# A change to a kernel

A Trainium2 kernel in raw Bass. Each change is traced through the code before it is run; then its result is given, and at the end why.

## The inputs

From the reference program:

~~~python
D_MODEL = 1024
BATCH = 1
SEQ = 1024
DEPTH = 1
DEC_BATCH = 8
DEC_SEQ = 8
PAST_LEN = 8192
PAGE_SIZE = 128
W_LRU = D_MODEL
LRU_BLOCKS = 8
LRU_BW = W_LRU // LRU_BLOCKS
CONV_W = 4
RG_C = 8.0
GLA_HEADS = 4
GLA_DK = (D_MODEL // 2) // GLA_HEADS
GLA_DV = D_MODEL // GLA_HEADS
GATE_RANK = 16
GATE_NORM = 16.0
CHUNK = 64
IN_SIZES = [W_LRU, W_LRU, GLA_HEADS * GLA_DK, GLA_HEADS * GLA_DK,
            GLA_HEADS * GLA_DV, GLA_HEADS * GLA_DV, GATE_RANK, 2 * D_MODEL]
N_IN = sum(IN_SIZES)
IN_SPLITS = [int(s) for s in np.cumsum(IN_SIZES)[:-1]]
EPS = 1e-6
kernel_name = "hawk_gla_parallel_gated_step"
_drawn_inputs = setup_inputs
def setup_inputs(seed: int = 0) -> dict:
    key = jax.random.key(seed)
    ks = jax.random.split(key, 24)
    nrm = lambda k_, shape, s: jax.random.normal(k_, shape, jnp.float32) * s
    u = jax.random.uniform(ks[9], (DEPTH, W_LRU), jnp.float32, 0.9, 0.999)
    s = u ** (1.0 / RG_C)
    lam = jnp.log(s) - jnp.log1p(-s)
    return {
        "x_prompt": nrm(ks[0], (BATCH, SEQ, D_MODEL), 1.0),
        "x_sample": nrm(ks[1], (DEC_BATCH, DEC_SEQ, D_MODEL), 1.0),
        "state_lru_h": nrm(ks[2], (DEPTH, DEC_BATCH, W_LRU), 0.5),
        "state_lru_conv": nrm(ks[3], (DEPTH, DEC_BATCH, CONV_W - 1, W_LRU), 1.0),
        "state_gla": nrm(ks[4], (DEPTH, DEC_BATCH, GLA_HEADS, GLA_DK, GLA_DV), 0.5),
        "norm_g": 1.0 + nrm(ks[5], (DEPTH, D_MODEL), 0.01),
        "w_in": nrm(ks[6], (DEPTH, D_MODEL, N_IN), D_MODEL ** -0.5),
        "conv_w": nrm(ks[7], (DEPTH, CONV_W, W_LRU), CONV_W ** -0.5),
        "conv_b": nrm(ks[8], (DEPTH, W_LRU), 0.01),
        "w_r": nrm(ks[10], (DEPTH, LRU_BLOCKS, LRU_BW, LRU_BW), LRU_BW ** -0.5),
        "b_r": nrm(ks[11], (DEPTH, W_LRU), 0.01),
        "w_i": nrm(ks[12], (DEPTH, LRU_BLOCKS, LRU_BW, LRU_BW), LRU_BW ** -0.5),
        "b_i": nrm(ks[13], (DEPTH, W_LRU), 0.01),
        "lam": lam,
        "w_a2": nrm(ks[14], (DEPTH, GATE_RANK, GLA_HEADS * GLA_DK), GATE_RANK ** -0.5),
        "b_a": nrm(ks[15], (DEPTH, GLA_HEADS * GLA_DK), 0.01),
        "gla_norm_g": 1.0 + nrm(ks[16], (DEPTH, GLA_HEADS * GLA_DV), 0.01),
        "w_lru_o": nrm(ks[17], (DEPTH, W_LRU, D_MODEL), W_LRU ** -0.5),
        "w_gla_o": nrm(ks[18], (DEPTH, GLA_HEADS * GLA_DV, D_MODEL), (GLA_HEADS * GLA_DV) ** -0.5),
        "b_merge": nrm(ks[19], (DEPTH, 2 * D_MODEL), 0.01),
        "w_out": nrm(ks[20], (DEPTH, D_MODEL, D_MODEL), D_MODEL ** -0.5),
        "final_norm_g": 1.0 + nrm(ks[21], (D_MODEL,), 0.01),
    }
def setup_inputs(seed=0):
    import zlib
    import numpy as np
    out = dict(_drawn_inputs(seed))
    spreads = {}
    factors = {'norm_g': 3.746,
     'b_r': 38.698,
     'b_i': 26.418,
     'b_a': 24.294,
     'gla_norm_g': 46.607,
     'b_merge': 28.717,
     'final_norm_g': 30.141,
     'conv_b': 3.263}
    for name, (base, spread) in spreads.items():
        noise = np.random.default_rng([zlib.crc32(name.encode()), seed]).standard_normal(out[name].shape)
        drawn = base * np.exp(spread * noise) if base else spread * noise
        out[name] = __import__('jax').numpy.asarray(drawn.astype(out[name].dtype))
    for name, factor in factors.items():
        out[name] = (out[name] * factor).astype(out[name].dtype)
    return out
~~~

## The kernel

This version passes the check below. Parts that the changes do not touch are left out, as marked.

~~~python
import concourse.bass as bass
from concourse import mybir
from contextlib import ExitStack
F32 = mybir.dt.float32
F32R = mybir.dt.float32r
BF16 = mybir.dt.bfloat16
U32 = mybir.dt.uint32
ALU = mybir.AluOpType
ACT = mybir.ActivationFunctionType
P = 128
D = 1024
KT = D // P
SEQ = 1024
# ... lines 14 to 16 left out
PIECE = 364
PIECES = 3
TOK = PIECE * PIECES
# ... lines 20 to 27 left out
NCHUNK = SEQ // CHUNK
TTILES = NCHUNK + 1
# ... lines 30 to 35 left out
COL_X, COL_Z, COL_Q, COL_K, COL_V, COL_ZG = 0, D, 2 * D, 2 * D + 512, 3 * D, 4 * D
# ... lines 37 to 40 left out
R_CONVW, R_CONVB, R_BR, R_BI, R_LAM, R_GN, R_BM, R_BA = 0, 4, 5, 6, 7, 8, 9, 11
R_H0, R_CS = 12, 20
NROW = R_CS + NSEQ * HIST
V_BR, V_BI, V_BMA, V_BMB, V_C, V_NC = range(6)
N_LRU, N_MIXA, N_GLA = 0, 2 * KT, 4 * KT
N_GB = N_GLA + 6 * HEADS
N_YB = N_GB + 8
ONE = 1
STARTS_AT_ONE = ("wa2_lo", "ma_ok", "wo_lo", "r_tanh", "i_tanh", "ga_tanh", "zg_silu", "x_tail", "i_done", "z_silu", "hz_ok",
# ... lines 50 to 65 left out
def build(nc, t, out):
    ctx = ExitStack()
    with ctx:
        base = -(-nc.sbuf_base // 32) * 32
        def at(name, shape, dt, offset):
            return nc.alloc_sbuf_tensor_at(name, shape, dt, offset=base + offset)
        TILE = TOK * 4
# ... lines 73 to 79 left out
        xn = at("xn", [P, 2, KT, TOK], F32R, o_xn)
        raw = at("raw", [P, 2, KT, P], F32, o_raw)
# ... lines 82 to 85 left out
        def take(name, shape, dt, size):
            h = at(name, shape, dt, a[0])
# ... lines 88 to 91 left out
        dvec = take("dvec", [P, KT, 6], F32, KT * 6 * 4)
# ... lines 93 to 112 left out
        def work(name, shape, dt, size):
            h = at(name, shape, dt, w[0])
# ... lines 115 to 119 left out
        tr = work("tr", [P, TOK], F32, TILE)
# ... lines 121 to 123 left out
        tz = work("tz", [P, TOK], F32, TILE)
        sz = work("sz", [P, TOK], F32, TILE)
# ... lines 126 to 130 left out
        xt = at("xt", [P, TTILES, D], F32, o_work)
        ngb = at("ngb", [P, D], F32, o_work + TTILES * D * 4)
        junk0 = at("junk0", [P, D], F32, o_work + (TTILES + 1) * D * 4)
        rows = at("rows", [NROW, D], F32, o_work + (TTILES + 2) * D * 4)
# ... lines 135 to 147 left out
        vv = work("vv", [P, TTILES, DV], F32, TTILES * DV * 4)
        att = work("att", [P, TTILES, P], F32, TTILES * P * 4)
        skeys = at("skeys", [P, NSEQ, P], F32R, w[0])
        kt = work("kt", [P, TOK], F32, TILE)
        kT = work("kT", [P, TTILES, P], F32, TTILES * P * 4)
# ... lines 153 to 162 left out
        assert o_glaconst + 2 * NTOK * 4 <= o_work
        w[0] = o_work
        ms = (whi, wlo)
        xr = work("xr", [P, 2, D], F32, 2 * D * 4)
        yy = work("yy", [P, 2, D], F32, 2 * D * 4)
        fng = work("fng", [P, D], F32, D * 4)
# ... lines 169 to 175 stand in the diff
            return ap.rearrange("p (a b) -> p a b", a=PIECES)
        scratch = nc.dram_tensor("branch_a", (KT, P, TOK), F32, kind="Internal").ap()
        def sem(name):
            return ctx.enter_context(nc.semaphore(name))
        s = {n: sem(n) for n in (
# ... lines 181 to 187 stand in the diff
            "dve_passed", "pe_passed", "sp_passed", "act_passed",
            "alo_in", "alo_hi", "alo_lo", "alo_mm", "alo_first", "alo_ok", "wa2_in", "wa2_hi", "wa2_lo", "att_zero", "c_full", "c_act", "c_dve",
            "g_abs", "g_exp", "g_ln", "g_ok", "b_ok", "q_ok", "k_ok", "lev_d", "lev_e", "lev_qk", "vT_ok",
            "kt_d", "kt_e", "kt_ok", "qb_e", "qb_ok", "dlast_ok", "st_ok", "ktm_ok", "att_step", "st0_in", "st_out", "st0_out",
            "smp_hi", "smp_lo", "smask_ok", "o_sq", "sq_sum", "n_rstd", "zg_tanh", "zg_silu", "o_norm", "og_ok",
# ... lines 193 to 196 left out
        s_raw = [sem(f"raw_in{n}") for n in range(2)]
# ... lines 198 to 220 left out
        w_in = t["w_in"][0].rearrange("(k p) n -> p k n", p=P)
# ... lines 222 to 226 left out
        y_rows = [(out[0][0], n * P, P) for n in range(NCHUNK)] + [(out[1].rearrange("a b d -> (a b) d"), 0, STOK)]
        def store_y(sp, n):
            dst, r0, nr = y_rows[n]
            sp.wait_ge(s["y_ok"], n + 1)
            sp.dma_start(dst[r0:r0 + nr, :], yy[0:nr, n % 2, :]).then_inc(y_out[n % 2], 16)
# ... lines 232 to 239 stand in the diff
            load_x(0)
            load_x(1)
# ... lines 242 to 258 stand in the diff
                sp.dma_start(raw[:, slot], src).then_inc(s_raw[slot], 16)
            def load_gates(i):
                sp.dma_start(graw[:, 0], t["w_r"][0][i]).then_inc(s["g_in"], 16)
                sp.dma_start(graw[:, 1], t["w_i"][0][i]).then_inc(s["g_in"], 16)
            sp.wait_ge(s["x_T"], TTILES)
            load_gates(0)
            sp.dma_start(araw[:, :, :], w_in[:, :, COL_A:COL_A + RANK]).then_inc(s["alo_in"], 16)
            with sp.Fori(1, KT) as i:
                load(2 * i, 0, w_in[:, :, bass.ds(i * P + COL_X, P)])
                load(2 * i + 1, 1, w_in[:, :, bass.ds(i * P + COL_Z, P)])
                sp.wait_ge(s["g_lo"], i)
                load_gates(i)
            load(N_MIXA, 0, w_in[:, :, COL_GA:COL_GA + P])
            with sp.Fori(0, KT - 1) as i:
                load(2 * i + N_MIXA + 1, 1, w_in[:, :, bass.ds(i * P + (COL_GA + P), P)])
                load(2 * i + N_MIXA + 2, 0, w_lo_v[:, :, bass.ds(i * P, P)])
            load(N_MIXA + 2 * KT - 1, 1, w_lo_v[:, :, (KT - 1) * P:D])
            with sp.Fori(0, HEADS) as h:
                for j, (col, step) in enumerate(((COL_Q, P), (COL_K, P), (COL_V, DV), (COL_V + P, DV), (COL_ZG, DV), (COL_ZG + P, DV))):
                    load(6 * h + (N_GLA + j), (N_GLA + j) % 2, w_in[:, :, bass.ds(h * step + col, P)])
            with sp.Fori(0, KT // 2) as i:
                for j in range(2):
                    load(2 * i + (N_GB + j), (N_GB + j) % 2, w_in[:, :, bass.ds(i * 2 * P + (COL_GB + j * P), P)])
            sp.wait_ge(s["ma_out"], 16 * KT)
            with sp.Fori(0, KT // 2) as i:
                for j in range(2):
                    load(2 * i + (N_YB + j), (N_YB + j) % 2, w_go_v[:, :, bass.ds(i * 2 * P + j * P, P)])
                    sp.wait_ge(s["job_done"], N_YB)
                    sp.wait_ge(s["wo_lo"], 2 * i + j + ONE)
                    sp.dma_start(woraw[:, :], t["w_out"][0][bass.ds(i * 2 * P + j * P, P), :]).then_inc(s["wo_in"], 16)
                    sp.wait_ge(merged[j], i + ONE)
                    sp.dma_start(mal[:, j, :], scratch[2 * i + j][:, 0:NTOK]).then_inc(mal_in[j], 16)
            sp.wait_ge(s["job_done"], N_YB + KT)
            sp.dma_start(fng[:, :], t["final_norm_g"].rearrange("(o d) -> o d", o=1).to_broadcast([P, D])).then_inc(s["fng_in"], 16)
            for n in range(TTILES):
                if n >= 2:
                    sp.wait_ge(s["y_res"], n - 1)
                src, r0, nr = x_rows[n]
                sp.dma_start(xr[0:nr, n % 2, :], src[r0:r0 + nr, :]).then_inc(s_xr[n % 2], 16)
                if n >= 1:
                    store_y(sp, n - 1)
            store_y(sp, TTILES - 1)
            for sm, v in ((y_out[0], 16 * 5), (y_out[1], 16 * 4), (s["tails_out"], 64), (s["st_out"], 16 * HEADS + ONE),
                          (s["st0_out"], 16 * HEADS + ONE), (s["ma_out"], 16 * KT)):
                sp.wait_ge(sm, v)
        @block.gpsimd
        def _(pool):
# ... lines 306 to 332 left out
            def lo(i, c):
                pool.wait_ge(s["hi_ok"], 2 * i + (c + 1))
                pool.tensor_tensor(wlo[:, c % 2], raw[:, c % 2], whi[:, c % 2].bitcast(F32), ALU.subtract).then_inc(s["lo_ok"], 1)
            with pool.Fori(0, (N_YB + KT) // 2) as i:
# ... lines 337 to 339 left out
        def _(pe):
# ... lines 341 to 344 left out
            def piece(c, b, mov, j, ks=range(KT)):
                for k in ks:
                    cols = slice(j * PIECE, (j + 1) * PIECE)
                    ins = split_product(ps[:, b + j, 0:PIECE], whi[:, c % 2, k, :], wlo[:, c % 2, k, :],
                                        mov[:, 0, k, cols], mov[:, 1, k, cols], k == 0, k == KT - 1)
                return ins
            def job(i, c, b, mov):
                pe.wait_ge(s["lo_ok"], 2 * i + (c + 1))
                for j in range(PIECES):
                    ins = piece(c, b, mov, j)
# ... lines 355 to 366 stand in the diff
            for n in range(4):
                x_transpose(n)
            pe.wait_ge(s["rows_in"], 16 * 10)
# ... lines 370 to 407 stand in the diff
            with pe.Fori(0, KT - 1) as i:
                pe.wait_ge(s["ga_tanh"], i + ONE)
                job(i, N_MIXA + 1, bankB, xn)
                pe.wait_ge(s["ga_first"], 1)
                pe.wait_ge(s["ma_ok"], i + ONE)
                pe.wait_ge(s["lo_ok"], 2 * i + (N_MIXA + 3))
                for k in range(KT):
                    pe.wait_ge(s["act_lo"], k + 1)
                    piece(N_MIXA + 2, bankA, act_s, 0, range(k, k + 1))
                piece(N_MIXA + 2, bankA, act_s, 1)
                piece(N_MIXA + 2, bankA, act_s, 2).then_inc(s["job_done"], 1)
            pe.wait_ge(s["ga_tanh"], KT - 1 + ONE)
            job(0, N_MIXA + 2 * KT - 1, bankB, act_s)
# ... lines 421 to 426 left out
            for j in range(PIECES):
                for k in range(KT):
                    for r in range(2):
                        ins = pe.matmul(ps[0:2 * RANK, bankA + j, 0:PIECE], aw[:, k, :], xn[:, r, k, j * PIECE:(j + 1) * PIECE],
# ... lines 431 to 434 left out
            with pe.Fori(0, HEADS) as h:
# ... lines 436 to 442 left out
                def diagonal(n):
                    def emit(b):
                        for c in range(4):
                            cols = slice((4 * n + c) * P, (4 * n + c + 1) * P)
                            ins = pe.matmul(ps[:, b, c * P:(c + 1) * P], kb[:, cols], qb[:, cols], start=True, stop=True)
# ... lines 448 to 466 left out
                def transposes(prefix, src, groups):
                    for name in groups:
                        g = "abc".index(name)
                        def emit(b):
                            if g == 2:
                                pe.sem_inc(s["pe_passed"], 1)
                            for n in range(4 * g, min(4 * g + 4, TTILES)):
# ... lines 474 to 493 left out
                def part(c, b, j, ks=range(KT)):
                    ins = piece(N_GLA + c, b, xn, j, ks)
                    if j == PIECES - 1 and ks[-1] == KT - 1:
                        ins.then_inc(s["job_done"], 1)
                def sample_output(b):
                    between = iter(range(2, KT - 1))
                    for d in range(VH):
# ... lines 501 to 503 left out
                        for q in range(NSEQ):
# ... lines 505 to 507 left out
                            if q in (2, 5) or (q == NSEQ - 1 and d == 0):
                                k = next(between)
                                part(5, bankB, 2, range(k, k + 1))
# ... lines 511 to 523 left out
                def start_job(c):
                    pe.wait_ge(s["lo_ok"], 6 * h + (N_GLA + c + 1))
                start_job(0)
                pe.wait_ge(s["zg_silu"], 2 * h + ONE)
                part(0, bankA, 0)
                part(0, bankA, 1)
                pe.wait_ge(s["alo_ok"], PIECES)
                part(0, bankA, 2)
# ... lines 532 to 537 left out
                part(1, bankB, 0)
                gate(2)
                part(1, bankB, 1)
                part(1, bankB, 2)
                start_job(2)
                pe.wait_ge(s["q_ok"], h + 1)
                part(2, bankA, 0)
# ... lines 545 to 547 left out
                part(2, bankA, 1)
                level(0)
                part(2, bankA, 2)
                level(1)
                start_job(3)
                part(3, bankB, 0)
# ... lines 554 to 556 left out
                part(3, bankB, 1, EARLY)
                transposes("vt0", vT, "bc")
                part(3, bankB, 1, LATE)
                level(3)
                part(3, bankB, 2)
                level(4)
                start_job(4)
                part(4, bankA, 0)
                level(5)
                part(4, bankA, 1)
# ... lines 567 to 569 left out
                part(4, bankA, 2, EARLY)
                transposes("vt1", vT, "bc")
                part(4, bankA, 2, LATE)
# ... lines 573 to 576 left out
                part(5, bankB, 0)
                transposes("kT", kt, "bc")
                part(5, bankB, 1, EARLY)
# ... lines 580 to 582 left out
                part(5, bankB, 1, LATE)
                outer(2)
                outer(3)
                part(5, bankB, 2, range(2))
# ... lines 587 to 596 left out
                part(5, bankB, 2, range(KT - 1, KT))
# ... lines 598 to 603 left out
            with pe.Fori(0, KT // 2) as i:
                for j, b in ((0, bankA), (1, bankB)):
                    pe.wait_ge(gb_tanh[j], i + ONE)
                    job(i, N_GB + j, b, xn)
            pe.wait_ge(s["act_lo"], 2 * KT)
            with pe.Fori(0, KT // 2) as i:
                for j, b in ((0, bankA), (1, bankB)):
                    pe.wait_ge(gb_tanh[j], KT // 2 + ONE)
                    pe.wait_ge(merged[j], i + ONE)
                    job(i, N_YB + j, b, act_s)
            pe.wait_ge(s["wo_lo"], KT + ONE)
            pe.wait_ge(merged[0], KT // 2 + ONE)
            def out_part(slot, e, ks):
                b = (bankA, bankB)[slot]
                for k in ks:
# ... lines 619 to 634 left out
            with pe.Fori(1, NCHUNK // 2) as i:
# ... lines 636 to 638 left out
            pe.wait_ge(s["y_res"], NCHUNK - 1)
            out_tile(NCHUNK, 0)
        @block.scalar
        def _(act):
            def hi(i, c):
                act.wait_ge(s_raw[c % 2], 16 * i + 16 * (c // 2 + 1))
# ... lines 645 to 651 stand in the diff
                nr = x_rows[n][2]
                act.wait_ge(s_x[n % 4], 16 * (n // 4 + 1))
                act.activation(junk0[0:nr, :], xt[0:nr, n, :], ACT.Square, accum_out=ssum[0:nr, n:n + 1]).then_inc(s["x_sq"], 1)
                act.wait_ge(s["x_sq"], n + 1)
                act.wait_ge(s["eps_ok"], 1)
# ... lines 657 to 665 stand in the diff
            for n in range(TTILES):
                x_hi(n)
                if n + 2 < TTILES:
# ... lines 669 to 709 stand in the diff
            act.wait_ge(s["hz_ok"], KT + ONE)
            act.wait_ge(s["x_tail"], KT + ONE)
            with act.Fori(0, KT - 2) as i:
                act.activation(act_s[:, 0, i, :], keep[:, i, :], ACT.Copy).then_inc(s["act_hi"], 1)
            act.wait_ge(s["job_done"], N_MIXA + 1)
            act.wait_ge(s["act_lo"], 1)
            act.activation(p3(keep[:, 0, :]), slot3(bankA), ACT.Tanh, scale=0.5, bias=dvec[:, 0, V_BMA:V_BMA + 1]).then_inc(s["ga_first"], 1)
# ... lines 717 to 719 left out
            with act.Fori(0, KT - 1) as i:
                act.wait_ge(s["job_done"], 2 * i + (N_MIXA + 2))
                act.sem_inc(s["act_passed"], 1)
                act.activation(p3(keep[:, i + 1, :]), slot3(bankB), ACT.Tanh, scale=0.5, bias=dvec[:, i + 1, V_BMA:V_BMA + 1]).then_inc(s["ga_tanh"], 1)
                hi(i, N_MIXA + 3)
                act.wait_ge(s["job_done"], 2 * i + (N_MIXA + 3))
                hi(i, N_MIXA + 4)
                act.wait_ge(s["ma_ok"], i + (ONE + 1))
                act.dma_start(scratch[i], keep[:, i, :]).then_inc(s["ma_out"], 16)
            hi(0, N_MIXA + 2 * KT + 1)
# ... lines 730 to 732 left out
            for j in range(PIECES):
                act.wait_ge(s["alo_mm"], j + 1)
                for r in (0, 2):
                    ins = act.activation(alo[r * A2:(r + 1) * A2, j * PIECE:(j + 1) * PIECE], ps[0:A2, bankA + j, 0:PIECE], ACT.Copy)
# ... lines 737 to 744 left out
            with act.Fori(0, HEADS) as h:
                def job_at(c):
                    act.wait_ge(s["job_done"], 6 * h + (N_GLA + c + 1))
# ... lines 748 to 759 left out
                def level_exp(l):
# ... lines 761 to 763 left out
                    for which, sign in ((0, -1.0), (1, 1.0)):
                        v = half(ring[l % 2][:, 0:n], m, which)
                        ins = act.activation(v, v, ACT.Exp, scale=sign / GATE_NORM)
# ... lines 767 to 773 left out
                act.activation(p3(qb[:, :]), slot3(bankA), ACT.Copy, scale=float(DK) ** -0.5).then_inc(s["q_ok"], 1)
                hi(3 * h, N_GLA + 2)
# ... lines 776 to 778 left out
                for j in range(PIECES):
                    full(f"g{j}")
                    act.sem_inc(s["act_passed"], 1)
                    act.activation(gb[:, j * PIECE:(j + 1) * PIECE], ps[:, bank(f"g{j}"), 0:PIECE], ACT.Identity,
                                   bias=vec[:, h, R_BA:R_BA + 1]).then_inc(s["c_act"], 1)
# ... lines 784 to 786 left out
                act.activation(dd[:, :], dd[:, :], ACT.Exp, scale=-1.0).then_inc(s["g_exp"], 1)
                act.wait_ge(s["g_exp"], h + 1)
                act.activation(dd[:, :], dd[:, :], ACT.Ln, bias=1.0).then_inc(s["g_ln"], 1)
                job_at(1)
                act.activation(p3(kb[:, :]), slot3(bankB), ACT.Copy).then_inc(s["k_ok"], 1)
                hi(3 * h, N_GLA + 3)
# ... lines 793 to 796 left out
                act.activation(p3(vT[:, :]), slot3(bankA), ACT.Copy).then_inc(s["vT_ok"], 1)
                hi(3 * h, N_GLA + 4)
# ... lines 799 to 806 left out
                act.activation(p3(vT[:, :]), slot3(bankB), ACT.Copy).then_inc(s["vT_ok"], 1)
                hi(3 * h, N_GLA + 5)
# ... lines 809 to 811 left out
                act.activation(dlast[:, 0:NCHUNK], gb[:, CHUNK - 1:SEQ:CHUNK], ACT.Exp, scale=1.0 / GATE_NORM)
                act.activation(dlast[:, NCHUNK:NCHUNK + NSEQ], gb[:, SEQ + SLEN - 1:NTOK:SLEN], ACT.Exp, scale=1.0 / GATE_NORM).then_inc(s["dlast_ok"], 1)
                act.wait_ge(s["kt_d"], h + 1)
                act.activation(kt[:, 0:NTOK], kt[:, 0:NTOK], ACT.Exp, scale=1.0 / GATE_NORM).then_inc(s["kt_e"], 1)
                act.wait_ge(s["lev_qk"], len(LEVELS) * (h + 1))
                act.activation(dd[:, :], gb[:, :], ACT.Exp, scale=1.0 / GATE_NORM).then_inc(s["qb_e"], 1)
                token_tiles("vt1", value1, "bc")
                job_at(4)
                act.activation(p3(vT[:, :]), slot3(bankA), ACT.Tanh, scale=0.5).then_inc(s["zg_tanh"], 1)
                hi(3 * h, N_GLA + 6)
# ... lines 822 to 832 left out
                def squares(cols):
                    for d in range(VH):
                        act.activation(qk[:, d, cols], oo[d][:, cols], ACT.Square).then_inc(s["o_sq"], 1)
                act.wait_ge(*emptied(h, "O11"))
                squares(slice(0, SEQ))
# ... lines 838 to 841 left out
                squares(slice(SEQ, TOK))
                job_at(5)
                act.wait_ge(s["zg_silu"], 2 * h + (ONE + 1))
                act.activation(p3(vT[:, :]), slot3(bankB), ACT.Tanh, scale=0.5).then_inc(s["zg_tanh"], 1)
                for j in range(PIECES):
                    full(f"nrm{j}")
                    act.activation(kt[:, j * PIECE:(j + 1) * PIECE], ps[:, bank(f"nrm{j}"), 0:PIECE], ACT.Ln,
                                   bias=ssum[:, 31:32]).then_inc(s["c_act"], 1)
                hi(3 * h, N_GLA + 7)
                act.wait_ge(*emptied(h, "nrm2"))
                act.activation(kt[:, :], kt[:, :], ACT.Exp, scale=-0.5).then_inc(s["n_rstd"], 1)
# ... lines 853 to 859 left out
            with act.Fori(0, KT) as i:
                act.activation(act_s[:, 0, i, :], keep[:, i, :], ACT.Copy).then_inc(s["act_hi"], 1)
            with act.Fori(0, KT // 2) as i:
                for j, b in ((0, bankA), (1, bankB)):
                    act.wait_ge(s["act_lo"], 2 * i + (KT + j + 1))
                    act.wait_ge(s["job_done"], 2 * i + (N_GB + j + 1))
                    act.activation(p3(keep[:, 2 * i + j, :]), slot3(b), ACT.Tanh, scale=0.5,
                                   bias=dvec[:, 2 * i + j, V_BMB:V_BMB + 1]).then_inc(gb_tanh[j], 1)
                    hi(i, N_GB + j + 2)
# ... lines 869 to 871 left out
            with act.Fori(0, KT // 2 - 1) as i:
                for j in range(2):
                    w_out_hi(i, j)
                    act.wait_ge(s["job_done"], 2 * i + (N_YB + j + 1))
                    hi(i, N_YB + j + 2)
# ... lines 877 to 883 left out
            act.wait_ge(s["job_done"], N_YB + KT - 1)
# ... lines 885 to 887 left out
            act.wait_ge(s["job_done"], N_YB + KT)
            act.wait_ge(merged[1], KT // 2 + ONE)
            act.activation(ms[0][:, 0, KT - 1, :], keep[:, KT - 1, 0:P], ACT.Copy).then_inc(s["m_hi"], 1)
            for n in range(TTILES):
                nr = x_rows[n][2]
                if n + 1 < TTILES:
# ... lines 894 to 897 left out
                act.activation(rstd[0:nr, 16 + n:17 + n], ssum[0:nr, 16 + n:17 + n], ACT.Sqrt, scale=1.0 / D,
                               bias=ssum[0:nr, 31:32]).then_inc(s["y_rms"], 1)
        @block.vector
        def _(dve):
            dve.memset(ssum[:, 31:32], EPS).then_inc(s["eps_ok"], 1)
            dve.memset(rows[:, :], 0.0).then_inc(s["pad_ok"], 1)
            dve.memset(xn[:, :, :, NTOK:TOK].bitcast(F32), 0.0).then_inc(s["pad_ok"], 1)
# ... lines 905 to 915 stand in the diff
                dve.reciprocal(rstd[0:nr, n:n + 1], rstd[0:nr, n:n + 1]).then_inc(s["x_rstd"], 1)
                dve.wait_ge(s["x_rstd"], n + 1)
                tile = xt[0:nr, n, :]
                dve.scalar_tensor_tensor(tile, tile, rstd[0:nr, n:n + 1], ngb[0:nr, :], ALU.mult, ALU.mult).then_inc(s["x_scaled"], 1)
            x_scale(0)
            x_scale(1)
            for n in range(TTILES):
                x_lo(n)
                if n + 2 < TTILES:
                    x_scale(n + 2)
                if n == 4:
                    dve.wait_ge(s["rows_T"], 1)
                    dve.tensor_copy(vec[:, :, :], ps[:, bankR, 0:KT * NROW].rearrange("p (k r) -> p k r", k=KT)).then_inc(s["vec_ok"], 1)
# ... lines 929 to 935 left out
            tiny_step(dve.tensor_scalar(r, e, 2.0, None, ALU.add))
# ... lines 937 to 940 left out
            for c in (15, 13, 11, 9, 7, 5, 3):
                tiny_step(dve.scalar_tensor_tensor(q, q, 1.0 / c, r, ALU.add, ALU.mult))
            tiny_step(dve.scalar_tensor_tensor(q, q, 1.0, e, ALU.add, ALU.mult))
            tiny_step(dve.tensor_scalar(mx, vec[:, :, R_LAM], -1.0, 0.0, ALU.mult, ALU.max))
            tiny_step(dve.scalar_tensor_tensor(v, q, 2.0, mx, ALU.mult, ALU.add))
            dve.tensor_scalar(dvec[:, :, V_C], v, RG_C / 2, None, ALU.mult)
            dve.tensor_scalar(dvec[:, :, V_NC], v, -RG_C / 2, None, ALU.mult)
            dve.tensor_scalar(dvec[:, :, V_BR:V_BI + 1], vec[:, :, R_BR:R_BI + 1], 0.5, None, ALU.mult)
            dve.tensor_scalar(dvec[:, :, V_BMA:V_BMB + 1], vec[:, :, R_BM:R_BM + 2], 0.5, None, ALU.mult).then_inc(s["dvec_ok"], 1)
            dve.wait_ge(s["x_T"], TTILES)
# ... lines 951 to 960 stand in the diff
                    wk = vec[:, i, R_CONVW + k:R_CONVW + k + 1]
                    for which, (dst, src) in enumerate(((xcp, xbuf[:, k:k + SEQ]), (xcq, hist[:, :, k:k + SLEN]))):
                        if k == 0:
                            ins = dve.tensor_scalar(dst, src, wk, vec[:, i, R_CONVB:R_CONVB + 1], ALU.mult, ALU.add)
                        else:
                            dve.wait_ge(s["conv_step"], 8 * i + (2 * k - 1 + which))
                            ins = dve.scalar_tensor_tensor(dst, src, wk, dst, ALU.mult, ALU.add)
                        ins.then_inc(s["conv_step"], 1)
                dve.tensor_copy(tails[:, i, T_C:T_C + HIST], xbuf[:, SEQ:SEQ + HIST])
                dve.tensor_copy(tails[:, i, T_C + HIST:NTAIL].rearrange("p (q n) -> p q n", q=NSEQ),
# ... lines 971 to 990 stand in the diff
                dve.wait_ge(s["m_ok"], i + 1)
                dve.wait_ge(s["i_x"], i + 1)
                dve.tensor_tensor(ti[:, :], ti[:, :], wt[:, :], ALU.mult).then_inc(s["u_ok"], 1)
                dve.wait_ge(s["u_ok"], i + 1)
                dve.wait_ge(s["fix_step"], 3 * i + 1)
                dve.tensor_tensor(first_u, first_u, fix[:, :], ALU.add).then_inc(s["fix_step"], 1)
                dve.memset(first_a, 0.0).then_inc(s["fix_step"], 1)
                dve.wait_ge(s["fix_step"], 3 * i + 3)
                dve.tensor_tensor_scan(hh[:, :], dec[:, :], ti[:, :], 0.0, ALU.mult, ALU.add).then_inc(s["h_ok"], 1)
                dve.wait_ge(s["h_ok"], i + 1)
                dve.wait_ge(s["z_silu"], i + (ONE + 1))
# ... lines 1002 to 1007 stand in the diff
                    dve.tensor_tensor(act_s[:, 1, i, :], keep[:, i, :], act_s[:, 0, i, :].bitcast(F32), ALU.subtract).then_inc(s["act_lo"], 1)
            dve.wait_ge(s["h_tail"], KT)
            split_operand(0)
            dve.wait_ge(s["alo_hi"], 1)
            dve.tensor_tensor(aw[:, :, RANK:2 * RANK], araw[:, :, :], aw[:, :, 0:RANK].bitcast(F32), ALU.subtract).then_inc(s["alo_lo"], 1)
            dve.wait_ge(s["ga_first"], 1)
            with dve.Fori(0, KT - 1) as i:
                dve.wait_ge(s["ga_tanh"], i + ONE)
                dve.wait_ge(s["job_done"], 2 * i + (N_MIXA + 3))
                dve.scalar_tensor_tensor(p3(keep[:, i, :]), p3(keep[:, i, :]), 1.0, slot3(bankA), ALU.add, ALU.mult).then_inc(s["ma_ok"], 1)
            dve.wait_ge(s["ga_tanh"], KT - 1 + ONE)
            dve.wait_ge(s["job_done"], N_MIXA + 2 * KT)
            dve.scalar_tensor_tensor(p3(keep[:, KT - 1, :]), p3(keep[:, KT - 1, :]), 1.0, slot3(bankB), ALU.add, ALU.mult).then_inc(s["ma_ok"], 1)
            for j in range(PIECES):
                cols = slice(j * PIECE, (j + 1) * PIECE)
                dve.wait_ge(s["alo_first"], j + 1)
                dve.tensor_tensor(alo[A2:2 * A2, cols], ps[0:A2, bankA + j, 0:PIECE], alo[0:A2, cols].bitcast(F32),
                                  ALU.subtract).then_inc(s["alo_ok"], 1)
# ... lines 1026 to 1032 left out
            with dve.Fori(0, HEADS) as h:
                def full(name):
                    dve.wait_ge(s["c_full"], full_at(h, name))
                def distance(l):
# ... lines 1037 to 1041 left out
                    dve.tensor_tensor(ring[l % 2][:, 0:n].rearrange("p (n m) -> p n m", m=2 * m), v,
                                      v[:, :, m - 1:m].to_broadcast([P, n // (2 * m), 2 * m]), ALU.subtract).then_inc(s["lev_d"], 1)
# ... lines 1044 to 1086 left out
                dve.tensor_tensor(wa2[2 * A2:3 * A2, :], wa2_raw[2 * A2:3 * A2, :], wa2[2 * A2:3 * A2, :].bitcast(F32),
                                  ALU.subtract).then_inc(s["wa2_lo"], 1)
                dve.wait_ge(s["g_ln"], h + 1)
                dve.scalar_tensor_tensor(gb[:, :], gb[:, :], 0.0, dd[:, :], ALU.min, ALU.subtract).then_inc(s["g_ok"], 1)
                dve.wait_ge(s["g_ok"], h + 1)
                dve.tensor_tensor_scan(gb[:, :], notfirst[:, :], gb[:, :], 0.0, ALU.mult, ALU.add).then_inc(s["b_ok"], 1)
# ... lines 1093 to 1102 left out
                for l in range(1, len(LEVELS)):
# ... lines 1104 to 1106 left out
                    if l == len(LEVELS) - 2:
                        dve.wait_ge(s["lev_qk"], h * len(LEVELS) + (l + 1))
                        for c0, c1, n in ((0, SEQ, CHUNK), (SEQ, NTOK, SLEN)):
                            v = gb[:, c0:c1].rearrange("p (c n) -> p c n", n=n)
                            ins = dve.tensor_tensor(kt[:, c0:c1].rearrange("p (c n) -> p c n", n=n),
                                                    v[:, :, n - 1:n].to_broadcast([P, (c1 - c0) // n, n]), v, ALU.subtract)
# ... lines 1113 to 1130 left out
                dve.scalar_tensor_tensor(p3(keep[:, 2 * h, :]), p3(vT[:, :]), 1.0, slot3(bankA), ALU.add, ALU.mult).then_inc(s["zg_silu"], 1)
                dve.wait_ge(s["dlast_ok"], h + 1)
                dve.wait_ge(s["st_out"], 16 * h + ONE)
                for n in range(NCHUNK // 2):
# ... lines 1135 to 1144 left out
                    dve.scalar_tensor_tensor(st[:, 2 * n + 1, :], st[:, 2 * n, :], dlast[:, 2 * n + 1:2 * n + 2], ps[:, b, DV:2 * DV],
                                             ALU.mult, ALU.add).then_inc(s["c_dve"], 1)
# ... lines 1147 to 1149 left out
                dve.tensor_tensor(svlo[0:STOK, :], vv[0:STOK, NCHUNK, :], svhi[0:STOK, :].bitcast(F32), ALU.subtract).then_inc(s["smp_lo"], 1)
# ... lines 1151 to 1153 left out
                def add_squares(m):
                    cols = (slice(0, SEQ), slice(SEQ, TOK))[m]
                    dve.wait_ge(s["o_sq"], 4 * h + (2 * m + 2))
                    dve.tensor_tensor(qk[:, 0, cols], qk[:, 0, cols], qk[:, 1, cols], ALU.add).then_inc(s["sq_sum"], 1)
# ... lines 1158 to 1168 left out
                dve.scalar_tensor_tensor(p3(keep[:, 2 * h + 1, :]), p3(vT[:, :]), 1.0, slot3(bankB), ALU.add, ALU.mult).then_inc(s["zg_silu"], 1)
                dve.wait_ge(s["n_rstd"], h + 1)
                for d in range(VH):
                    dve.scalar_tensor_tensor(oo[d][:, :], oo[d][:, :], vec[:, 2 * h + d, R_GN:R_GN + 1], kt[:, :], ALU.mult, ALU.mult).then_inc(s["o_norm"], 1)
# ... lines 1173 to 1179 left out
            def merge(i, j):
                b = (bankA, bankB)[j]
                dve.wait_ge(s["wo_hi"], 2 * i + (j + 1))
                dve.tensor_tensor(wos[:, 1, 2 * i + j, :], woraw[:, :], wos[:, 0, 2 * i + j, :].bitcast(F32), ALU.subtract).then_inc(s["wo_lo"], 1)
                tile = keep[:, 2 * i + j, :]
                dve.wait_ge(s["job_done"], 2 * i + (N_YB + j + 1))
                dve.scalar_tensor_tensor(p3(tile), p3(tile), 1.0, slot3(b), ALU.add, ALU.mult).then_inc(s["yb_part"], 1)
                dve.wait_ge(s["yb_part"], 2 * i + (j + 1))
                dve.wait_ge(mal_in[j], 16 * (i + 1))
                dve.tensor_tensor(tile[:, 0:NTOK], tile[:, 0:NTOK], mal[:, j, :], ALU.add).then_inc(merged[j], 1)
            def first_lo(m):
                ks = (slice(0, KT - 1), slice(KT - 1, KT))[m]
                dve.wait_ge(s["m_hi"], m + 1)
                dve.tensor_tensor(ms[1][:, 0, ks, :], keep[:, ks, 0:P], ms[0][:, 0, ks, :].bitcast(F32), ALU.subtract).then_inc(s["m_lo"], 1)
# ... lines 1194 to 1200 left out
            def merged_lo(n):
                nr = x_rows[n][2]
                dve.wait_ge(s["m_hi"], n + 2)
                dve.tensor_tensor(ms[1][:, n % 2, :, 0:nr], keep[:, :, n * P:n * P + nr], ms[0][:, n % 2, :, 0:nr].bitcast(F32),
                                  ALU.subtract).then_inc(s["m_lo"], 1)
            for n in range(TTILES):
# ... lines 1207 to 1217 left out
                dve.scalar_tensor_tensor(y.rearrange("p (a b) -> p a b", a=2), ps[0:nr, b:b + 2, :], 0.25,
                                         xr[0:nr, n % 2, :].rearrange("p (a b) -> p a b", a=2), ALU.mult, ALU.add).then_inc(s["y_res"], 1)
# ... lines 1220 to 1243 left out
~~~

## The check

Each version is built for the chip and then run in the instruction-level simulator with its race detector on. The run must end, and the outputs must be finite and agree with the reference within bounds. A version can fail by a data race, a semaphore race, a deadlock, NaN or inf, wrong values, a read of memory that it has not written, or a refusal by the build. The simulator fills memory that was never written with NaN and refuses most reads of bytes that still belong to an earlier tile.

## Change 1, to the kernel above

~~~diff
--- before.py
+++ after.py
@@ -169,7 +169,7 @@
         junk1 = work("junk1", [P, D], F32, D * 4)
         ps = ctx.enter_context(nc.psum_tensor("ps", [P, 8, 512], F32))
         bankA, bankB = 0, 3
-        bankX, bankR = (3, 6), 5
+        bankX, bankR = (slice(6, 8), slice(4, 6)), 2
         def slot3(b):
             return ps[:, b:b + PIECES, 0:PIECE]
         def p3(ap):
@@ -181,7 +181,7 @@
             "rows_in", "ng_in", "ident_ok", "rows_T", "vec_ok", "dvec_ok", "tiny_ok", "masks_ok", "pool_step",
             "x_sq", "x_rms", "x_rstd", "x_scaled", "x_T", "x_hi", "x_lo", "pad_ok", "eps_ok",
             "hi_ok", "lo_ok", "job_done",
-            "g_in", "g_hi", "g_lo", "x_evac", "hist_ok", "conv_step", "x_tail", "xc_hi", "xc_lo", "z_tanh", "z_silu", "z_copy",
+            "g_in", "g_hi", "g_lo", "x_evac", "hist_ok", "conv_step", "x_tail", "xc_hi", "xc_lo", "z_tanh", "z_silu",
             "r_done", "i_done", "r_tanh", "i_tanh", "a_ok", "t_ok", "i_x", "a_sq", "w_ok", "m_ok", "u_ok",
             "fix_step", "h_ok", "hz_ok", "h_tail", "tails_T", "tails_ok", "tails_out",
             "act_hi", "act_lo", "ga_first", "ga_tanh", "ma_ok", "ma_out",
@@ -232,8 +232,6 @@
         block = ctx.enter_context(nc.Block())
         @block.sync
         def _(sp):
-            def row(r, ap):
-                sp.dma_start(rows[r:r + ap.shape[0], 0:ap.shape[1]], ap).then_inc(s["rows_in"], 16)
             def load_x(n):
                 src, r0, nr = x_rows[n]
                 sp.dma_start(xt[0:nr, n, :], src[r0:r0 + nr, :]).then_inc(s_x[n % 4], 16)
@@ -242,17 +240,12 @@
             load_x(2)
             sp.dma_start(raw[:, 0], w_in[:, :, COL_X:COL_X + P]).then_inc(s_raw[0], 16)
             load_x(3)
-            sp.wait_ge(s["pad_ok"], 1)
-            row(R_CONVW, t["conv_w"][0])
-            for r, name in ((R_CONVB, "conv_b"), (R_BR, "b_r"), (R_BI, "b_i"), (R_LAM, "lam"), (R_GN, "gla_norm_g"), (R_BA, "b_a")):
-                row(r, t[name])
-            row(R_BM, t["b_merge"].rearrange("o (r d) -> (o r) d", r=2))
-            row(R_H0, t["state_lru_h"][0])
-            row(R_CS, t["state_lru_conv"][0].rearrange("b k w -> (b k) w"))
-            for n in range(4, TTILES):
+            sp.wait_ge(s["x_sq"], 1)
+            load_x(4)
+            sp.dma_start(raw[:, 1], w_in[:, :, COL_Z:COL_Z + P]).then_inc(s_raw[1], 16)
+            for n in range(5, TTILES):
                 sp.wait_ge(s["x_sq"], n - 3)
                 load_x(n)
-            sp.dma_start(raw[:, 1], w_in[:, :, COL_Z:COL_Z + P]).then_inc(s_raw[1], 16)
             def load(n, slot, src):
                 sp.wait_ge(s["lo_ok"], n - 1)
                 sp.sem_inc(s["sp_passed"], 1)
@@ -355,12 +348,12 @@
                 ins.then_inc(s["job_done"], 1)
             def x_transpose(n):
                 nr = x_rows[n][2]
-                b = bankX[n % 2]
+                pair = ps[:, bankX[n % 2], :]
                 pe.wait_ge(s["x_scaled"], n + 1)
                 if n >= 2:
                     pe.wait_ge(s["x_lo"], n - 1)
                 for k in range(KT):
-                    ins = pe.transpose(ps[:, b + k // 4, (k % 4) * P:(k % 4) * P + nr], xt[0:nr, n, k * P:(k + 1) * P],
+                    ins = pe.transpose(pair[:, k // 4, (k % 4) * P:(k % 4) * P + nr], xt[0:nr, n, k * P:(k + 1) * P],
                                        ident[0:nr, 0:nr])
                 ins.then_inc(s["x_T"], 1)
             pe.wait_ge(s["ident_ok"], 1)
@@ -370,38 +363,50 @@
             for k in range(KT):
                 ins = pe.transpose(ps[:, bankR, k * NROW:(k + 1) * NROW], rows[:, k * P:(k + 1) * P], ident[0:NROW, 0:NROW])
             ins.then_inc(s["rows_T"], 1)
+            FIRST, SECOND = range(KT // 2), range(KT // 2, KT)
+            pe.wait_ge(s["x_lo"], 3)
+            pe.wait_ge(s["lo_ok"], 1)
+            piece(0, bankA, xn, 0, FIRST)
             x_transpose(4)
-            pe.wait_ge(s["lo_ok"], 1)
-            piece(0, bankA, xn, 0)
+            piece(0, bankA, xn, 0, SECOND)
             x_transpose(5)
+            pe.wait_ge(s["lo_ok"], 2)
+            piece(1, bankB, xn, 0, FIRST)
             x_transpose(6)
+            piece(1, bankB, xn, 0, SECOND)
+            x_transpose(7)
             pe.wait_ge(s["x_lo"], 6)
-            piece(0, bankA, xn, 1, range(KT // 2))
-            x_transpose(7)
+            piece(0, bankA, xn, 1, FIRST)
             x_transpose(8)
-            piece(0, bankA, xn, 1, range(KT // 2, KT))
+            piece(0, bankA, xn, 1, SECOND)
+            pe.wait_ge(s["x_lo"], TTILES - 1)
+            piece(1, bankB, xn, 1)
             pe.wait_ge(s["x_lo"], TTILES)
             pe.wait_ge(s["pad_ok"], 2)
+            pe.wait_ge(s["vec_ok"], 1)
             piece(0, bankA, xn, 2).then_inc(s["job_done"], 1)
-            pe.wait_ge(s["vec_ok"], 1)
-            def z_and_gates(i):
-                pe.wait_ge(s["i_tanh"], i + ONE)
-                job(i, N_LRU + 1, bankB, xn)
+            piece(1, bankB, xn, 2).then_inc(s["job_done"], 1)
+            def gate_pair(i):
                 pe.wait_ge(s["xc_lo"], i + 1)
                 pe.wait_ge(s["g_lo"], i + 1)
-                for g, b in ((0, bankA), (1, bankB)):
-                    if g == 1:
-                        pe.wait_ge(s["z_copy"], i + 1)
+                pe.wait_ge(s["z_silu"], i + (ONE + 1))
+                for g, b in ((1, bankB), (0, bankA)):
+                    if g == 0:
+                        pe.wait_ge(s["x_evac"], i + 2)
+                        pe.wait_ge(s["r_tanh"], i + ONE)
                     for j in range(PIECES):
                         cols = slice(j * PIECE, (j + 1) * PIECE)
                         ins = split_product(ps[:, b + j, 0:PIECE], ghi[:, g, :], glo[:, g, :], xcs[:, 0, cols], xcs[:, 1, cols],
                                             True, True)
                     ins.then_inc(s["r_done"] if g == 0 else s["i_done"], 1)
             with pe.Fori(0, KT - 1) as i:
-                z_and_gates(i)
-                pe.wait_ge(s["r_tanh"], i + (ONE + 1))
+                pe.wait_ge(s["x_evac"], i + 1)
+                pe.wait_ge(s["r_tanh"], i + ONE)
                 job(i, N_LRU + 2, bankA, xn)
-            z_and_gates(KT - 1)
+                gate_pair(i)
+                pe.wait_ge(s["i_tanh"], i + (ONE + 1))
+                job(i, N_LRU + 3, bankB, xn)
+            gate_pair(KT - 1)
             pe.wait_ge(s["r_tanh"], KT + ONE)
             job(0, N_MIXA, bankA, xn)
             pe.wait_ge(s["i_tanh"], KT + ONE)
@@ -645,7 +650,16 @@
                 if not isinstance(i, int) or c >= 2:
                     act.wait_ge(s["job_done"], 2 * i + (c - 1))
                 act.activation(whi[:, c % 2], raw[:, c % 2], ACT.Copy).then_inc(s["hi_ok"], 1)
+            def row(r, ap):
+                act.dma_start(rows[r:r + ap.shape[0], 0:ap.shape[1]], ap).then_inc(s["rows_in"], 16)
             act.dma_start(ngb[:, :], t["norm_g"][0:1, :].to_broadcast([P, D])).then_inc(s["ng_in"], 16)
+            act.wait_ge(s["pad_ok"], 1)
+            row(R_CONVW, t["conv_w"][0])
+            for r, name in ((R_CONVB, "conv_b"), (R_BR, "b_r"), (R_BI, "b_i"), (R_LAM, "lam"), (R_GN, "gla_norm_g"), (R_BA, "b_a")):
+                row(r, t[name])
+            row(R_BM, t["b_merge"].rearrange("o (r d) -> (o r) d", r=2))
+            row(R_H0, t["state_lru_h"][0])
+            row(R_CS, t["state_lru_conv"][0].rearrange("b k w -> (b k) w"))
             act.wait_ge(s["eps_ok"], 1)
             act.activation(rstd[:, 31:32], ssum[:, 31:32], ACT.Sqrt)
             def x_rms(n):
@@ -657,9 +671,9 @@
                 act.activation(rstd[0:nr, n:n + 1], ssum[0:nr, n:n + 1], ACT.Sqrt, scale=1.0 / D, bias=ssum[0:nr, 31:32]).then_inc(s["x_rms"], 1)
             def x_hi(n):
                 nr = x_rows[n][2]
-                b = bankX[n % 2]
                 act.wait_ge(s["x_T"], n + 1)
-                act.activation(xn[:, 0, :, n * P:n * P + nr], ps[:, b:b + 2, :].rearrange("p a (c n) -> p (a c) n", n=P)[:, :, 0:nr],
+                act.activation(xn[:, 0, :, n * P:n * P + nr].rearrange("p (a c) n -> p a c n", a=2),
+                               ps[:, bankX[n % 2], :].rearrange("p a (c n) -> p a c n", n=P)[:, :, :, 0:nr],
                                ACT.Copy).then_inc(s["x_hi"], 1)
             x_rms(0)
             x_rms(1)
@@ -669,41 +683,65 @@
                     x_rms(n + 2)
                 if n == 1:
                     hi(0, 0)
-            hi(0, 1)
+                if n == 3:
+                    hi(0, 1)
             act.wait_ge(s["vec_ok"], 1)
             act.activation(tiny[:, 0, :], vec[:, :, R_LAM], ACT.Abs).then_inc(s["tiny_ok"], 1)
             act.wait_ge(s["tiny_ok"], 1)
             act.activation(tiny[:, 0, :], tiny[:, 0, :], ACT.Exp, scale=-1.0).then_inc(s["tiny_ok"], 1)
             act.wait_ge(s["x_T"], TTILES)
             act.wait_ge(s["x_lo"], TTILES)
-            with act.Fori(0, KT) as i:
-                act.wait_ge(s["job_done"], 2 * i + 1)
+            def evacuate_x(i):
                 act.wait_ge(s["x_tail"], i + ONE)
                 act.activation(xbuf[:, HIST:HIST + 2 * PIECE].rearrange("p (a b) -> p a b", a=2), ps[:, bankA:bankA + 2, 0:PIECE], ACT.Copy)
                 act.activation(xbuf[:, HIST + 2 * PIECE:XS], ps[:, bankA + 2, 0:SEQ - 2 * PIECE], ACT.Copy)
                 act.activation(xbuf[:, XS:XW].rearrange("p (q n) -> p q n", q=NSEQ)[:, :, HIST:HIST + SLEN],
                                ps[:, bankA + 2, SEQ - 2 * PIECE:NTOK - 2 * PIECE].rearrange("p (q n) -> p q n", q=NSEQ),
                                ACT.Copy).then_inc(s["x_evac"], 1)
-                hi(i, 2)
+            def gate_hi(i):
                 act.wait_ge(s["g_in"], 32 * (i + 1))
-                act.wait_ge(s["i_done"], i + ONE)
                 act.activation(ghi[:, :, :], graw[:, :, :], ACT.Copy).then_inc(s["g_hi"], 1)
+            def conv_hi(i):
                 act.wait_ge(s["conv_step"], 8 * (i + 1))
                 act.activation(xcs[:, 0, :], xc[:, :], ACT.Copy).then_inc(s["xc_hi"], 1)
-                hi(i, 3)
+            def z_tanh(i):
+                act.wait_ge(s["job_done"], 2 * i + 2)
+                act.wait_ge(s["z_silu"], i + ONE)
+                act.activation(p3(tz[:, :]), slot3(bankB), ACT.Tanh, scale=0.5).then_inc(s["z_tanh"], 1)
+            def gates_tanh(i):
                 act.wait_ge(s["dvec_ok"], 1)
-                act.wait_ge(s["r_done"], i + 1)
-                act.activation(p3(tr[:, :]), slot3(bankA), ACT.Tanh, scale=0.5, bias=dvec[:, i, V_BR:V_BR + 1]).then_inc(s["r_tanh"], 1)
                 act.wait_ge(s["i_done"], i + (ONE + 1))
                 act.wait_ge(s["hz_ok"], i + ONE)
                 act.activation(p3(ti[:, :]), slot3(bankB), ACT.Tanh, scale=0.5, bias=dvec[:, i, V_BI:V_BI + 1]).then_inc(s["i_tanh"], 1)
-                act.wait_ge(s["z_copy"], i + 1)
-                act.activation(tz[:, :], sz[:, :], ACT.Tanh, scale=0.5).then_inc(s["z_tanh"], 1)
+                act.wait_ge(s["r_done"], i + 1)
+                act.activation(p3(tr[:, :]), slot3(bankA), ACT.Tanh, scale=0.5, bias=dvec[:, i, V_BR:V_BR + 1]).then_inc(s["r_tanh"], 1)
+            def decay(i):
                 act.wait_ge(s["r_tanh"], i + (ONE + 1))
                 act.activation(dec[:, :], tr[:, :], ACT.Exp, scale=dvec[:, i, V_NC:V_NC + 1], bias=dvec[:, i, V_NC:V_NC + 1]).then_inc(s["a_ok"], 1)
                 act.activation(wt[:, :], tr[:, :], ACT.Tanh, scale=dvec[:, i, V_C:V_C + 1], bias=dvec[:, i, V_C:V_C + 1]).then_inc(s["t_ok"], 1)
+            def decay_root(i):
                 act.wait_ge(s["w_ok"], i + 1)
                 act.activation(wt[:, :], wt[:, :], ACT.Sqrt, scale=0.25).then_inc(s["m_ok"], 1)
+            hi(0, 2)
+            evacuate_x(0)
+            gate_hi(0)
+            z_tanh(0)
+            hi(0, 3)
+            conv_hi(0)
+            with act.Fori(0, KT - 1) as i:
+                act.wait_ge(s["job_done"], 2 * i + 3)
+                evacuate_x(i + 1)
+                gates_tanh(i)
+                hi(i, 4)
+                gate_hi(i + 1)
+                decay(i)
+                conv_hi(i + 1)
+                decay_root(i)
+                z_tanh(i + 1)
+                hi(i, 5)
+            gates_tanh(KT - 1)
+            decay(KT - 1)
+            decay_root(KT - 1)
             act.wait_ge(s["alo_in"], 16)
             act.activation(aw[:, :, 0:RANK], araw[:, :, :], ACT.Copy).then_inc(s["alo_hi"], 1)
             hi(0, N_MIXA + 2)
@@ -905,11 +943,13 @@
             dve.wait_ge(s["ng_in"], 16)
             def x_lo(n):
                 nr = x_rows[n][2]
-                b = bankX[n % 2]
                 cols = slice(n * P, n * P + nr)
                 dve.wait_ge(s["x_hi"], n + 1)
-                dve.tensor_tensor(xn[:, 1, :, cols], ps[:, b:b + 2, :].rearrange("p a (c n) -> p (a c) n", n=P)[:, :, 0:nr],
-                                  xn[:, 0, :, cols].bitcast(F32), ALU.subtract).then_inc(s["x_lo"], 1)
+                for a in range(2):
+                    ks = slice(a * KT // 2, (a + 1) * KT // 2)
+                    ins = dve.tensor_tensor(xn[:, 1, ks, cols], ps[:, bankX[n % 2], :].rearrange("p a (c n) -> p a c n", n=P)[:, a, :, 0:nr],
+                                            xn[:, 0, ks, cols].bitcast(F32), ALU.subtract)
+                ins.then_inc(s["x_lo"], 1)
             def x_scale(n):
                 nr = x_rows[n][2]
                 dve.wait_ge(s["x_rms"], n + 1)
@@ -951,10 +991,11 @@
             dve.memset(xbuf[:, 0:HIST], 0.0)
             dve.memset(xc[:, NTOK:TOK], 0.0)
             hist = xbuf[:, XS:XW].rearrange("p (q n) -> p q n", q=NSEQ)
-            with dve.Fori(0, KT) as i:
+            def conv(i):
                 dve.tensor_copy(hist[:, :, 0:HIST], vec[:, i, R_CS:NROW].rearrange("p (q n) -> p q n", q=NSEQ)).then_inc(s["hist_ok"], 1)
                 dve.wait_ge(s["hist_ok"], i + 1)
                 dve.wait_ge(s["x_evac"], i + 1)
+                dve.wait_ge(s["i_x"], i)
                 xcp = xc[:, 0:SEQ]
                 xcq = xc[:, SEQ:NTOK].rearrange("p (q n) -> p q n", q=NSEQ)
                 for k in range(CONV):
@@ -971,20 +1012,23 @@
                                 hist[:, :, SLEN:SLEN + HIST]).then_inc(s["x_tail"], 1)
                 dve.wait_ge(s["g_hi"], i + 1)
                 dve.tensor_tensor(glo[:, :, :], graw[:, :, :], ghi[:, :, :].bitcast(F32), ALU.subtract).then_inc(s["g_lo"], 1)
+            def conv_lo(i):
                 dve.wait_ge(s["xc_hi"], i + 1)
                 dve.tensor_tensor(xcs[:, 1, :], xc[:, :], xcs[:, 0, :].bitcast(F32), ALU.subtract).then_inc(s["xc_lo"], 1)
-                dve.wait_ge(s["job_done"], 2 * i + 2)
-                dve.tensor_copy(p3(sz[:, :]), slot3(bankB)).then_inc(s["z_copy"], 1)
+            def z_silu(i):
+                dve.wait_ge(s["hz_ok"], i + ONE)
+                dve.wait_ge(s["z_tanh"], i + 1)
+                dve.scalar_tensor_tensor(p3(sz[:, :]), p3(tz[:, :]), 1.0, slot3(bankB), ALU.add, ALU.mult).then_inc(s["z_silu"], 1)
+            def gated_input(i):
                 dve.wait_ge(s["i_tanh"], i + (ONE + 1))
                 dve.scalar_tensor_tensor(ti[:, :], ti[:, :], 1.0, xc[:, :], ALU.add, ALU.mult).then_inc(s["i_x"], 1)
+            def input_scale(i):
                 dve.wait_ge(s["a_ok"], i + 1)
                 dve.tensor_tensor(hh[:, :], dec[:, :], dec[:, :], ALU.mult).then_inc(s["a_sq"], 1)
                 dve.wait_ge(s["a_sq"], i + 1)
                 dve.wait_ge(s["t_ok"], i + 1)
                 dve.scalar_tensor_tensor(wt[:, :], hh[:, :], 1.0, wt[:, :], ALU.add, ALU.mult).then_inc(s["w_ok"], 1)
-                dve.wait_ge(s["z_tanh"], i + 1)
-                dve.wait_ge(s["z_copy"], i + 1)
-                dve.scalar_tensor_tensor(sz[:, :], tz[:, :], 1.0, sz[:, :], ALU.add, ALU.mult).then_inc(s["z_silu"], 1)
+            def recurrence(i):
                 first_a = dec[:, SEQ:NTOK:SLEN]
                 first_u = ti[:, SEQ:NTOK:SLEN]
                 dve.tensor_tensor(fix[:, :], first_a, vec[:, i, R_H0:R_H0 + NSEQ], ALU.mult).then_inc(s["fix_step"], 1)
@@ -1002,6 +1046,19 @@
                 dve.tensor_tensor(keep[:, i, :], hh[:, :], sz[:, :], ALU.mult).then_inc(s["hz_ok"], 1)
                 dve.tensor_copy(tails[:, i, T_H:T_H + 1], hh[:, SEQ - 1:SEQ])
                 dve.tensor_copy(tails[:, i, T_H + 1:T_H + 1 + NSEQ], hh[:, SEQ + SLEN - 1:NTOK:SLEN]).then_inc(s["h_tail"], 1)
+            conv(0)
+            z_silu(0)
+            conv_lo(0)
+            with dve.Fori(0, KT - 1) as i:
+                gated_input(i)
+                conv(i + 1)
+                input_scale(i)
+                conv_lo(i + 1)
+                recurrence(i)
+                z_silu(i + 1)
+            gated_input(KT - 1)
+            input_scale(KT - 1)
+            recurrence(KT - 1)
             def split_operand(first):
                 with dve.Fori(0, KT) as i:
                     dve.wait_ge(s["act_hi"], i + (first + 1))
~~~

### Trace

1. The diff, hunk by hunk.
 - `bankX` becomes `(slice(6, 8), slice(4, 6))` and `bankR` becomes 2. `z_copy` is removed.
 - The ten `row` DMAs move from sync to scalar. Sync loads `raw[:, 1]` earlier, after `x_sq` 1.
 - `x_transpose` indexes a bank pair. The PE prologue interleaves pieces of jobs 0 and 1 with transposes 4 to 8.
 - `z_and_gates` becomes `gate_pair`, with job 2i+2 ahead of it and job 2i+3 behind it. It has new waits on `x_evac`, `z_silu` and `r_tanh`.
 - Scalar: `x_hi` takes a four-dimensional view, `hi(0, 1)` moves to n == 3, and the block loop is pipelined.
 - Vector: `x_lo` is split in two, and the block loop is pipelined. `z_silu` now reads `slot3(bankB)` directly.

2. Bank map of the prologue. Even tiles transpose into banks 6 and 7, odd tiles into 4 and 5, and rows into bank 2. The rows take 8 * 44 = 352 columns, which fits in 512. Can bank 2 be overwritten too early? `piece(0, bankA, xn, 2)` writes bank 0+2 and follows `pe.wait_ge(s["vec_ok"], 1)`, so the vector copy has finished. Job 1's piece 0 writes bank 3, outside both pairs. Its piece 1 writes bank 4 after `x_lo` 8, meaning tiles 0 to 7 have been read. Its piece 2 writes bank 5 after `x_lo` 9. Transpose n waits for `x_lo` n-1, so tile n-2 has left its pair. The banks are clean. The Trainium skill's PSUM page has `first_mm` clear only its own bank, so transposes in other banks do not disturb the half-finished accumulation in bank 0.

3. Token coverage of the pieces. Columns 0..363 need tiles 0 to 2 (`x_lo` 3). Columns 364..727 need tiles 2 to 5 (`x_lo` 6). Columns 728..1091 need everything plus the padding (`x_lo` 9, `pad_ok` 2). All of these waits are present.

4. Can the prologue stall? PE waits for `lo_ok` 2 after transpose 5. `hi(0, 1)` is issued on scalar after `x_hi(3)`, which needs only `x_T` 4. Its input DMA is behind `x_sq` 1. Row loads wait for `pad_ok` 1, an early vector memset, and ten increments of 16 meet `rows_in` 160. Vector reaches `rows_T` after `x_lo(4)`, while PE issues the row transposes before transpose 4. Nothing circular.

5. Operands of `x_hi` and `x_lo`. `x_hi` has three free dimensions (a=2, c=4, n), on both sides of the same shape. `x_lo` handles one half at a time with two free dimensions, and has one PSUM input and one SBUF input. The increment is on the second half of an in-order engine. No illegal operand is seen.

6. Pipelined block, first trip. Scalar: `hi(0, 2)` waits for `job_done` 1. `evacuate_x(0)` waits for `x_tail` 1, its starting value, and raises `x_evac` to 1. Then come `gate_hi(0)`, `z_tanh(0)` at `job_done` 2, `hi(0, 3)`, and `conv_hi(0)` at `conv_step` 8. Vector: `conv(0)`, `z_silu(0)` raising `z_silu` to 2, then `conv_lo(0)`. PE at i=0: `x_evac` 1 and `r_tanh` 1 pass, and job 2 gives `job_done` 3. `gate_pair(0)` writes bankB after `z_silu` 2. Its bankA half waits for `x_evac` 2, which `evacuate_x(1)` gives after `job_done` 3 and `x_tail` 2. Scalar's `gates_tanh(0)` then sees `i_done` 2 and `r_done` 1, and PE's `i_tanh` 2 releases job 3.

7. Buffer reuse in a middle trip, i=3. Could `gate_hi(4)` overwrite `ghi` while `gate_pair(3)` still reads it? `gates_tanh(3)` precedes it on scalar and waits for `i_done` 5 and `r_done` 4. The same order protects `glo` (vector waits for `g_hi` 5) and `xcs` (`conv_hi(4)`, then `xc_hi` 5). `conv(4)` writes `xc` after `i_x` 4, the last read of `xc` by `gated_input(3)`. `sz` is rewritten after `hz_ok` 5. `gates_tanh(4)` waits for `hz_ok` 5, so `ti` and, after it, `dec` are free. `hi(3, 4)` waits for `job_done` 9, the end of job 8 in the same slot. These all close.

8. Last trip and epilogue. The PE loop runs i=0..6. At i=6, `gate_pair(6)` waits for `x_evac` 8. `evacuate_x(7)`, called with i+1 at i=6, raises it to 8, so that passes. Job 15 then follows `i_tanh` 8.
 PE next calls `gate_pair(KT - 1)`, i=7. `xc_lo` 8, `g_lo` 8 and `z_silu` 9 (the latter starts at one) are reachable, and the bankB half issues. For g == 0 the line `pe.wait_ge(s["x_evac"], i + 2)` asks for 9.

9. Can `x_evac` reach 9? Its increment stands in `evacuate_x`, called once with 0 and seven times with i+1, which gives 8. Does it start at one? The printed part of `STARTS_AT_ONE` lacks it, though the list continues on left-out lines. Its users settle the base: `conv(i)` waits for `x_evac` i+1 before reading the block that evacuation i wrote. A start of one would let `conv(0)` read `xbuf` before any evacuation, and the original vector loop used the same i+1. The waits that allow for a start of one carry `ONE`; this one does not. So the base is zero and the maximum is 8.

10. Could a left-out increment follow later? Scalar's epilogue `gates_tanh(KT - 1)` waits for `r_done` 8, which comes only from the blocked bankA half. Scalar therefore stops there and never reaches its later left-out lines. Vector's `gated_input(7)` passes on `i_tanh` 9, but `input_scale(7)` then waits for `a_ok` 8 from scalar's `decay`, beyond that stop. Sync is held by later `lo_ok` values, which need further jobs. Nothing can supply the ninth count.

11. Weighing. The block index 7 has no following x job, yet the shared helper asks for the evacuation of block 8. That wait fails on every schedule. No earlier race, unwritten read or illegal operand was found in the printed lines. The forecast is a run that proceeds through seven trips, then hangs with PE at `x_evac` 9 and scalar at `r_done` 8.

Verdict before the run: it deadlocks (chance of passing: 3 in 100).

### Result

The version deadlocked.

~~~text
DeadlockException: Deadlock detected!
simulate(): machine quiescent with 13 timeline(s) still parked — deadlock:
  The program has branches, so an instruction said to be still to come may never run.
  Core 0: PE is stuck at I-945 (EventSemaphore, just before kernel.py:335): x_evac (Sem124) is 8 and must be >= 9. Everything found on this core that adds to it has run; ACT I-2852 (Activation, kernel.py:698) is the last in program order.
  Core 0: ACT is stuck at I-2924 (Activation, kernel.py:717): r_done (Sem132) is 7 and must be >= 8. PE I-954 (Matmult, kernel.py:337) would add 1, but comes 9 instructions after I-945, where PE is stuck.
  Core 0: DVE is stuck at I-3819 (TensorTensor, ke
~~~

## Trying a fix

Steps 8 and 9 found it: PE's `x_evac` 8 against 9 is `gate_pair(KT - 1)` asking for an eighth-block evacuation, and ACT's `r_done` 7 against 8 follows. The call must ask for `KT`; `r_tanh` already guards `bankA` there. No other printed wait has this slip.

~~~diff
--- before.py
+++ after.py
@@ -387,5 +387,5 @@
             piece(0, bankA, xn, 2).then_inc(s["job_done"], 1)
             piece(1, bankB, xn, 2).then_inc(s["job_done"], 1)
-            def gate_pair(i):
+            def gate_pair(i, evacuated):
                 pe.wait_ge(s["xc_lo"], i + 1)
                 pe.wait_ge(s["g_lo"], i + 1)
@@ -393,5 +393,5 @@
                 for g, b in ((1, bankB), (0, bankA)):
                     if g == 0:
-                        pe.wait_ge(s["x_evac"], i + 2)
+                        pe.wait_ge(s["x_evac"], evacuated)
                         pe.wait_ge(s["r_tanh"], i + ONE)
                     for j in range(PIECES):
@@ -404,8 +404,8 @@
                 pe.wait_ge(s["r_tanh"], i + ONE)
                 job(i, N_LRU + 2, bankA, xn)
-                gate_pair(i)
+                gate_pair(i, i + 2)
                 pe.wait_ge(s["i_tanh"], i + (ONE + 1))
                 job(i, N_LRU + 3, bankB, xn)
-            gate_pair(KT - 1)
+            gate_pair(KT - 1, KT)
             pe.wait_ge(s["r_tanh"], KT + ONE)
             job(0, N_MIXA, bankA, xn)
~~~

The loop keeps its waits of `i + 2`; the last call asks for 8, which `evacuate_x(7)` supplies. Its `bankA` last held block 6's gate, whose read `r_tanh` 8 covers. Then `r_done` 8 frees `gates_tanh(KT - 1)`, `decay` and `recurrence`, and `r_tanh` 9 admits job 16, whose weights `hi(6, 4)` prepared. The remaining risk is a second fault in the later phases, likely only if a left-out line uses `bankR` or a changed ordering. Chance of passing: 86 in 100.

The patched version passed the check.

The run confirms that all phases after the hang end with correct values; no chip ran it. The patch cures the fault and gives up no overlap: loop waits are unchanged, and the last wait adds no order, since `xc_lo` 8 already follows `conv(7)` and so `x_evac` 8. One phrase needs correcting: "an eighth-block evacuation" was the missing ninth one, of block index 8. Nor must the call ask for `KT`: with no `x_evac` wait at all in that call, the order would be the same. No other printed place needs mending.

## Why change 1 failed

A wait must not ask for more than the semaphore's starting value and its increments together can supply. The `i + 2` is right in the loop, where job 2i+2 has just put the next block's x into `bankA`. The old `z_and_gates` needed no such wait: `xc_lo` follows the convolution and so the evacuation. On a chip (not run) the same wait would hang; the Trainium skill's page on debugging hangs lists unsatisfiable waits as a cause.

The trace in hindsight. The cause was found, too. Steps 8 and 9 decided it, and step 10 carried it to ACT; these hold.

Step 9 inferred that `x_evac` starts at zero while part of `STARTS_AT_ONE` was left out; the message's count of 8 settles that. Step 10's claim that nothing can supply the ninth count is settled by the report that everything found that adds to it has run. The closures of steps 2 to 7 are consistent with the patched version's pass in the simulator, which keeps those lines apart from where the wait's count comes from; that pass proves nothing about a chip.

To carry over. When a loop is software-pipelined and its last trip is peeled into a call of the shared helper, evaluate each wait in that helper at the last index against the starting value plus the total of the increments, above all a wait that refers to the next trip's work.
